# A change to a kernel

A Trainium2 kernel in Tile. Each change is traced through the code before it is run; then its result is given, and at the end why.

## The inputs

From the reference program:

~~~python
D_MODEL = 1024
BATCH = 1
SEQ = 512
DEPTH = 1
N_META = 16
POOL_WIDTH = D_MODEL
POOL_GROUPS = 4
POOL_GROUP_DIM = POOL_WIDTH // POOL_GROUPS
POOL_WINDOWS = (2, 4, 8, 16)
SSM_EXPAND = 2
D_INNER = SSM_EXPAND * D_MODEL
SSM_HEAD_DIM = 64
SSM_HEADS = D_INNER // SSM_HEAD_DIM
SSM_GROUPS = 8
HEADS_PER_GROUP = SSM_HEADS // SSM_GROUPS
D_STATE = 128
CONV_WIDTH = 4
CHUNK = 128
D_XBC = D_INNER + 2 * SSM_GROUPS * D_STATE
D_FF = 4 * D_MODEL
N_BRANCHES = 2
EPS = 1e-5
OFF_POOL = 0
OFF_Z = OFF_POOL + POOL_WIDTH
OFF_XBC = OFF_Z + D_INNER
OFF_DT = OFF_XBC + D_XBC
OFF_GATE = OFF_DT + SSM_HEADS
IN_COLS = OFF_GATE + N_BRANCHES * D_MODEL
kernel_name = "hybrid_pool_ssd_gated_parallel"
_drawn_inputs = setup_inputs
def setup_inputs(seed: int = 0) -> dict:
    key = jax.random.key(seed)
    ks = jax.random.split(key, 24)
    f32 = jnp.float32
    nrm = lambda k, shape, s: jax.random.normal(k, shape, f32) * s
    dt_init = jnp.exp(jax.random.uniform(ks[9], (DEPTH, SSM_HEADS), f32, np.log(1e-3), np.log(1e-1)))
    return {
        "x": nrm(ks[0], (BATCH, SEQ, D_MODEL), 1.0),
        "meta_tokens": nrm(ks[1], (N_META, D_MODEL), 1.0),
        "mix_norm_w": 1.0 + nrm(ks[2], (DEPTH, D_MODEL), 0.02),
        "w_in": nrm(ks[3], (DEPTH, D_MODEL, IN_COLS), D_MODEL ** -0.5),
        "b_gate": nrm(ks[4], (DEPTH, N_BRANCHES * D_MODEL), 0.02),
        "pool_w_group": nrm(ks[5], (DEPTH, POOL_GROUPS, POOL_GROUP_DIM, POOL_GROUP_DIM), POOL_GROUP_DIM ** -0.5),
        "pool_scale": 1.0 + nrm(ks[6], (DEPTH, POOL_WIDTH), 0.02),
        "w_pool_up": nrm(ks[7], (DEPTH, POOL_WIDTH, D_MODEL), POOL_WIDTH ** -0.5),
        "conv_w": nrm(ks[8], (DEPTH, CONV_WIDTH, D_XBC), CONV_WIDTH ** -0.5),
        "conv_b": nrm(ks[10], (DEPTH, D_XBC), 0.02),
        "dt_bias": dt_init + jnp.log(-jnp.expm1(-dt_init)),
        "a_log": jnp.log(jax.random.uniform(ks[11], (DEPTH, SSM_HEADS), f32, 1.0, 16.0)),
        "d_skip": 1.0 + nrm(ks[12], (DEPTH, SSM_HEADS), 0.02),
        "ssd_norm_w": 1.0 + nrm(ks[13], (DEPTH, D_INNER), 0.02),
        "w_ssd_out": nrm(ks[14], (DEPTH, D_INNER, D_MODEL), D_INNER ** -0.5),
        "w_o": nrm(ks[15], (DEPTH, D_MODEL, D_MODEL), D_MODEL ** -0.5),
        "mlp_norm_w": 1.0 + nrm(ks[16], (DEPTH, D_MODEL), 0.02),
        "w_ff1": nrm(ks[17], (DEPTH, D_MODEL, D_FF), D_MODEL ** -0.5),
        "w_ff2": nrm(ks[18], (DEPTH, D_FF, D_MODEL), 0.5 * D_FF ** -0.5),
        "final_norm_w": 1.0 + nrm(ks[19], (D_MODEL,), 0.02),
    }
def setup_inputs(seed=0):
    import zlib
    import numpy as np
    out = dict(_drawn_inputs(seed))
    spreads = {}
    factors = {'mix_norm_w': 3.344,
     'b_gate': 8.0,
     'pool_scale': 6.852,
     'conv_b': 24.968,
     'd_skip': 64.0,
     'ssd_norm_w': 48.392,
     'mlp_norm_w': 16.776,
     'final_norm_w': 8.091}
    for name, (base, spread) in spreads.items():
        noise = np.random.default_rng([zlib.crc32(name.encode()), seed]).standard_normal(out[name].shape)
        drawn = base * np.exp(spread * noise) if base else spread * noise
        out[name] = __import__('jax').numpy.asarray(drawn.astype(out[name].dtype))
    for name, factor in factors.items():
        out[name] = (out[name] * factor).astype(out[name].dtype)
    return out
~~~

## The kernel

This version passes the check below. Parts that the changes do not touch are left out, as marked.

~~~python
from contextlib import ExitStack, nullcontext
import numpy as np
import concourse.bass as bass
from concourse import mybir
from concourse._compat import with_exitstack
from concourse.masks import make_identity
F32 = mybir.dt.float32
F32R = mybir.dt.float32r
AF = mybir.ActivationFunctionType
ALU = mybir.AluOpType
P = 128
D = 1024
SEQ = 512
NM = 16
L = SEQ + NM
# ... lines 16 to 18 left out
R = 4
HEADS = 32
# ... lines 21 to 46 left out
def kernel_body(ctx: ExitStack, tc, xT, x, w, f1, f2, vec, fnw, out):
    nc = tc.nc
    act, dve, pe, pool = nc.scalar, nc.vector, nc.tensor, nc.gpsimd
    const = ctx.enter_context(tc.tile_pool(name="const", bufs=1, side="left"))
# ... lines 51 to 54 left out
    nblk = [0]
    def block_tiles():
        b = nblk[0]
        nblk[0] += 1
        return (b, wp.tile([P, 1024], F32, tag="raw", name=f"raw{b}", bufs=3),
                wp.tile([P, 1024], F32R, tag="whi", name=f"whi{b}"),
                wp.tile([P, 1024], F32R, tag="wlo", name=f"wlo{b}"))
    def block_load(t, c):
        nc.sync.dma_start(t[1][:, c], w[t[0], :, c])
    def block_part(t, c):
        block_load(t, c)
        block_split(t, c)
    def block_split(t, c):
        b, raw, hi, lo = t
        act.copy(hi[:, c], raw[:, c])
        split_end[0] = dve.tensor_tensor(lo[:, c], raw[:, c], hi[:, c].bitcast(F32), op=ALU.subtract)
    split_end = [None]
    def block():
        t = block_tiles()
        block_part(t, slice(0, 1024))
        return t[2:]
    def raw_block():
        b = nblk[0]
        nblk[0] += 1
        t = wp.tile([P, 1024], F32, tag="raw", name=f"raw{b}", bufs=3)
        nc.sync.dma_start(t, w[b])
        return t
    def split_form(src, c, name):
        hi = wp.tile([P, 1024], F32R, tag="whi", name=f"whi{name}")
        lo = wp.tile([P, 1024], F32R, tag="wlo", name=f"wlo{name}")
        act.copy(hi[:, c], src[:, c])
        dve.tensor_tensor(lo[:, c], src[:, c], hi[:, c].bitcast(F32), op=ALU.subtract)
        return hi, lo
    def units():
        while True:
            hi, lo = block()
            for j in range(NK):
                yield hi[:, j * P : (j + 1) * P], lo[:, j * P : (j + 1) * P]
    def mm3s(ps, pairs, first=True, last=True):
        for n, ((ah, al), (bh, bl)) in enumerate(pairs):
            pe.matmul(ps, ah, bh, start=first and n == 0, stop=False)
            pe.matmul(ps, ah, bl, start=False, stop=False)
        for n, ((ah, al), (bh, bl)) in enumerate(pairs):
            pe.matmul(ps, al, bh, start=False, stop=last and n == len(pairs) - 1)
    ident = const.tile([P, P], F32, name="ident")
    make_identity(nc, ident)
    ones_r = const.tile([P, P], F32R, name="ones_r")
    ones_f = const.tile([P, P], F32, name="ones_f")
    dve.memset(ones_f, 1.0)
    dve.tensor_copy(ones_r, ones_f)
    tri = const.tile([P, P], F32, name="tri")
    pool.affine_select(out=tri, in_=ones_f, compare_op=ALU.is_ge, fill=0.0, base=0,
                       pattern=[[1, P]], channel_multiplier=-1)
    sel = const.tile([P, 2, P], F32, name="sel")
    dve.tensor_copy(sel[:, 0, :], ident[:, P - 1 : P].to_broadcast([P, P]))
    dve.tensor_copy(sel[:, 1, :], ident[:, NM - 1 : NM].to_broadcast([P, P]))
    eps = const.tile([P, 1], F32, name="eps")
    dve.memset(eps, EPS)
    vs = const.tile([P, V_N], F32, name="vs")
    nc.scalar.dma_start(vs, vec)
# ... lines 115 to 124 stand in the diff
    ul = [up.tile([P, 64 + SEQ], F32R, name=f"ul{k}")[:, 64 - NM :] for k in range(NK)]
    gc_stack = ExitStack()
    gc = gc_stack.enter_context(tc.tile_pool(name="gc", bufs=2, side="left", reuse_waits="tile"))
    m1p = ctx.enter_context(tc.tile_pool(name="m1p", bufs=1, side="right", reuse_waits="tile"))
    m1 = [m1p.tile([P, SEQ], F32, tag=f"m1_{d}", name=f"m1_{d}") for d in range(NK)]
    def psum2(name):
        return psa.tile([P, 1024], F32, tag="mm", name=name)
    def psum1(name):
        return psb.tile([P, 512], F32, tag="s", name=name)
    def proj_step(outs, k, wblk, rhs):
        wh, wl = (t[:, k * P : (k + 1) * P] for t in wblk)
        for o, c in outs:
            pe.matmul(o, wh, rhs[0][k][:, c], start=k == 0, stop=False)
            pe.matmul(o, wh, rhs[1][k][:, c], start=False, stop=False)
        for o, c in outs:
            pe.matmul(o, wl, rhs[0][k][:, c], start=False, stop=k == NK - 1)
    def proj(outs, wblk, rhs):
        for part in range(2):
            for k in range(NK):
                wt = wblk[part][:, k * P : (k + 1) * P]
                for o, c in outs:
                    pe.matmul(o, wt, rhs[0][k][:, c], start=part == 0 and k == 0, stop=part == 1 and k == NK - 1)
                    if part == 0:
                        pe.matmul(o, wt, rhs[1][k][:, c], start=False, stop=False)
    def wide(ps, skip=0):
        h = (L - skip) // 2
        runs = [(ps[:, 512 - h : 512], slice(skip, skip + h)),
                (ps[:, 512 : 512 + h], slice(skip + h, L))]
        return runs, ps[:, 512 - h : 512 + h]
    def narrow(ps):
        return [(ps, slice(NM, L))]
    pre_stack = ExitStack()
    pre = pre_stack.enter_context(tc.tile_pool(name="pre", bufs=1, side="right"))
    xt = [pre.tile([P, L], F32, name=f"xt{k}") for k in range(NK)]
    xh = [pre.tile([P, 64 + SEQ], F32R, name=f"xh{k}")[:, 64 - NM :] for k in range(NK)]
    xl = [pre.tile([P, 64 + SEQ], F32R, name=f"xl{k}")[:, 64 - NM :] for k in range(NK)]
    pre.tile([P, 24], F32, name="x_pad")
    rsb = pre.tile([P, L], F32, name="rsb")
    q = pre.tile([P, L], F32, name="q")
    X, U = (xh, xl), (uh, ul)
    H = HEADS
    HF = (slice(0, HALF), slice(HALF, L))
    pdt = [psum1(f"pdt{i}") for i in range(2)]
    pB, pC = psum2("px0_16"), psum2("px0_24")
    (runsB, viewB), (runsC, viewC) = wide(pB), wide(pC, NM - 4)
    b = nblk[0]
    nblk[0] += 1
    wdt = pre.tile([P, NK, H], F32, name="wdt")
    wB, wC = block_tiles(), block_tiles()
    e32 = pre.tile([P, 2 * H], F32, name="e32")[:, :H]
    dve.tensor_tensor(e32, ident[:, :H], ident[:, H : 2 * H], op=ALU.add)
    for c in (2, 3):
        dve.tensor_tensor(e32, e32, ident[:, c * H : (c + 1) * H], op=ALU.add)
    for n in range(WARM):
        pe.matmul(pdt[1].rearrange("p (a b) -> p a b", a=4), ones_r,
                  ones_r.unsqueeze(1).to_broadcast([P, 4, P]), start=True, stop=True)
    def x_load(k):
        nc.sync.dma_start(xt[k], xT[:, k, :])
    def x_split(k):
        act.activation(xh[k], xt[k], AF.Copy, scale=col(V_MIX, k))
        dve.scalar_tensor_tensor(xl[k], xt[k], col(V_MIX, k), xh[k].bitcast(F32),
                                 op0=ALU.mult, op1=ALU.subtract)
    def dt_step(kb):
        for i, run in enumerate(HF):
            for c in range(4):
                k = kb + c
                pe.matmul(pdt[i][c * H : (c + 1) * H, :HALF], wdt[:, k, :], xt[k][:, run],
# ... lines 192 to 197 left out
    for t in (wB, wC):
        block_part(t, slice(0, 256))
# ... lines 200 to 203 left out
    for t in (wB, wC):
        block_part(t, slice(256, 512))
    bc_step(1)
    def square(k):
        if k == 0:
            act.activation(q, xt[k], AF.Square)
        else:
            s = pre.tile([P, L], F32, tag="sq", name=f"sq{k}", bufs=2)
            act.activation(s, xt[k], AF.Square)
            dve.tensor_tensor(q, q, s, op=ALU.add)
    for k in range(2, NK):
        if k > 2:
            x_load(k)
        x_split(k)
        if k == 2:
            nc.sync.dma_start(wdt.rearrange("p k h -> p (k h)"), w[b, :, : NK * H])
            dve.tensor_tensor(wdt, wdt, vs[:, V_MIX : V_MIX + NK].unsqueeze(2).to_broadcast([P, NK, H]), op=ALU.mult)
        if k == 4:
            for t in (wB, wC):
                block_part(t, slice(512, 1024))
        bc_step(k)
        if k % 4 == 3:
            dt_step(k - 3)
        square(k - 2)
    dts_ = pre.tile([P, L], F32, name="dtp")
    for i, run in enumerate(HF):
        act.copy(dts_[:, run], pdt[i][:, :HALF])
    pdv = psum1("pdv")
    for o, n, at in ((0, P, lambda c: NM + c * P), (P, NM, lambda c: 0)):
        for c in range(4):
            pe.matmul(pdv[c * H : (c + 1) * H, o : o + n], e32, dts_[:, at(c) : at(c) + n], start=True, stop=True)
    for k in (NK - 2, NK - 1):
        square(k)
    def col_sums(name, qt, n2, tags, bufs=1):
        qh = n2.tile(list(qt.shape), F32R, tag=tags[0], name=f"qh{name}", bufs=bufs)
        ql = n2.tile(list(qt.shape), F32R, tag=tags[1], name=f"ql{name}", bufs=bufs)
        act.copy(qh, qt)
        dve.tensor_tensor(ql, qt, qh.bitcast(F32), op=ALU.subtract)
        return qh, ql
    NT = L // 6
    pn = psum1("pn1")
    for c in range(6):
        pe.matmul(pn[:NT, c : c + 1], q[:, c * NT : (c + 1) * NT], ones_f[:, :1], start=True, stop=True)
    rs = pre.tile([NT, 6], F32, name="rs")
    rsh = pre.tile([NT, 6], F32R, name="rsh")
    rsl = pre.tile([NT, 6], F32R, name="rsl")
    act.activation(rs, pn[:NT, :6], AF.Sqrt, bias=eps[:NT], scale=1.0 / D)
    dve.reciprocal(rs, rs)
    dve.tensor_copy(rsh, rs)
    dve.tensor_tensor(rsl, rs, rsh.bitcast(F32), op=ALU.subtract)
    dg = []
    for t, name in ((rsh, "dgh"), (rsl, "dgl")):
        d = pre.tile([NT, 6, NT], F32R, tag="sq", name=name, bufs=2)
        dve.tensor_tensor(d, ident[:NT, :NT].unsqueeze(1).to_broadcast([NT, 6, NT]),
                          t.bitcast(F32).unsqueeze(2).to_broadcast([NT, 6, NT]), op=ALU.mult)
        dg.append(d)
    for i in range(2):
        pb = psum1(f"pb1_{i}")
        c = slice(3 * i, 3 * i + 3)
        for n in range(2):
            pe.matmul(pb[:, : 3 * NT], ones_r[:NT], dg[n][:, c, :].rearrange("p a b -> p (a b)"),
                      start=n == 0, stop=n == 1)
        act.copy(rsb[:, i * HALF : (i + 1) * HALF], pb[:, :HALF])
    dts = ExitStack()
    dp = dts.enter_context(tc.tile_pool(name="dp", bufs=1, side="right"))
# ... lines 269 to 274 stand in the diff
        dve.tensor_tensor(v[r, :P], pdv[r, :P], rsb[r, NM + c * P : NM + (c + 1) * P], op=ALU.mult)
    dve.tensor_tensor(v[:, P:], pdv[:, P : P + NM], rsb[:, :NM], op=ALU.mult)
    act.activation(e, v, AF.Abs, bias=col(V_DTB, 0))
    act.activation(e, e, AF.Exp, scale=-1.0)
    ea = dp.tile([P, 1], F32, name="ea")
    act.activation(ea, col(V_AL, 0), AF.Exp)
    dve.tensor_scalar(s, e, 2.0, None, op0=ALU.add)
    dve.reciprocal(s, s)
    dve.tensor_tensor(s, s, e, op=ALU.mult)
    dve.tensor_tensor(s2, s, s, op=ALU.mult)
    dve.tensor_scalar(pl, s2, 1.0 / 15, None, op0=ALU.mult)
    for k in range(6, 0, -1):
        dve.scalar_tensor_tensor(pl, pl, 1.0 / (2 * k + 1), s2, op0=ALU.add, op1=ALU.mult)
    dve.scalar_tensor_tensor(pl, pl, 1.0, s, op0=ALU.add, op1=ALU.mult)
    dve.tensor_scalar(v, v, col(V_DTB, 0), 0.0, op0=ALU.add, op1=ALU.max)
    dve.scalar_tensor_tensor(dt, pl, 2.0, v, op0=ALU.mult, op1=ALU.add)
    dve.tensor_scalar(v, dt, ea, -1.0, op0=ALU.mult, op1=ALU.mult)
    for c in (slice(0, P), slice(P, W)):
        n = c.stop - c.start
        dve.tensor_tensor_scan(acs[:, c], ones_f[:, :n], v[:, c], 0.0, op0=ALU.mult, op1=ALU.add)
    acs_d = dram.tile([H, SEQ], F32, name="acs_d")
    for c in range(4):
        nc.gpsimd.dma_start(acs_d[:, c * P : (c + 1) * P], acs[c * H : (c + 1) * H, :P])
    def dt_out():
# ... lines 299 to 314 stand in the diff
    u_d = [dram.tile([P, 2 * TN], F32, name=f"u_d{k}") for k in range(NK)]
    def norm_u():
        for k in range(NK):
            dve.scalar_tensor_tensor(xt[k], xt[k], col(V_MIX, k), rsb, op0=ALU.mult, op1=ALU.mult)
            nc.gpsimd.dma_start(u_d[k], xt[k][:, SKIP:])
            act.copy(uh[k], xt[k])
            dve.tensor_tensor(ul[k], xt[k], uh[k].bitcast(F32), op=ALU.subtract)
    def conv(dst, src, ct):
        n = dst.shape[-1]
        e = src.shape[-1] - n
        act.activation(dst, src[:, e:], AF.Identity, bias=col(V_CB, ct), scale=col(V_CW, ct * 4 + 3))
        for j in range(1, 4):
            o = max(0, j - e)
            dve.scalar_tensor_tensor(dst[:, o:], src[:, e + o - j : e + n - j],
                                     col(V_CW, ct * 4 + 3 - j), dst[:, o:], op0=ALU.mult, op1=ALU.add)
        act.activation(dst, dst, AF.Silu)
    def group_tiles(g):
        xc = gc.tile([P, 2, L], F32, tag="xc", name=f"xc{g}")
        bt = gc.tile([P, L], F32, tag="bt", name=f"bt{g}")
        ct = gc.tile([P, SEQ], F32, tag="ct", name=f"ct{g}")
        zt = gc.tile([P, 2, SEQ], F32, tag="zt", name=f"zt{g}", bufs=1)
        return xc, bt, ct, zt
    def first_raw(name, ps, skip):
        r = pre.tile([P, L - skip], F32, tag="raw0", name=f"raw0_{name}", bufs=4)
        act.copy(r, ps)
        dve.tensor_tensor(r, r, rsb[:, skip:], op=ALU.mult)
        return r
    def group_proj(g, cur, gate=None):
        first = g == 0
        xc, bt, ct, zt = cur
        for dst, t, skip in ((bt, 16 + g, 0), (ct, 24 + g, NM - 4), (xc[:, 0, :], 2 * g, 0),
                             (xc[:, 1, :], 2 * g + 1, 0)):
            if first and (dst is bt or dst is ct):
                view = viewB if dst is bt else viewC
            else:
                runs, view = wide(psum2(f"px{g}_{t}"), skip)
                proj(runs, block(), X if first else U)
            conv(dst, first_raw(t, view, skip) if first else view, t)
            yield
        if gate is not None:
            gate_pool(gate)
            yield
        ps = psum2(f"pz{g}")
        for i in range(2):
            with tc.issue_after(done[0].ins) if g == 1 else nullcontext():
                wt = block()
            proj(narrow(ps[:, i * SEQ : (i + 1) * SEQ]), wt, X if first else U)
        zf = zt.rearrange("p i t -> p (i t)")
        if first:
            dve.tensor_tensor(zt, ps.rearrange("p (i t) -> p i t", i=2),
                              rsb[:, NM:].unsqueeze(1).to_broadcast([P, 2, SEQ]), op=ALU.mult)
            act.activation(zf, zf, AF.Silu)
        else:
            act.activation(zf, ps, AF.Silu)
        yield
    def bc(ap, n):
        return ap.unsqueeze(len(ap.shape)).to_broadcast(list(ap.shape) + [n])
    def ssd(g, cur):
        xc, bt, ct, zt = cur
        hs = slice(R * g, R * g + R)
        tok = lambda c: slice(NM + c * P, NM + (c + 1) * P)
        ctok = lambda c: slice(c * P, (c + 1) * P)
        flat = lambda t: t.rearrange("p r d -> p (r d)")
# ... lines 378 to 397 stand in the diff
                for i in range(2):
                    o = c * 256 + i * P
                    pe.transpose(pt[:, o : o + P], xc[:, i, tok(2 * b + c)], ident)
            dve.tensor_tensor(xdt[:, 2 * b : 2 * b + 2, :, :],
# ... lines 402 to 409 stand in the diff
        for j in range(2):
            js = slice(64 * j, 64 * j + 64)
            act.activation(eb[js, :, :], ap[js, :, j, :], AF.Exp)
        dm = abc.rearrange("p r (c l) -> p r c l", c=4)
        for r in range(R):
            for c in range(4):
                if r < 2:
                    act.activation(dm[:, r, c, :], dm[:, r, c, :], AF.Relu, scale=-1.0,
                                   bias=dtok[:, 1, c, R * g + r : R * g + r + 1])
                else:
                    dve.tensor_scalar(dm[:, r, c, :], dm[:, r, c, :], dtok[:, 1, c, R * g + r : R * g + r + 1],
                                      0.0, op0=ALU.subtract, op1=ALU.min)
        def decay():
            act.activation(abc[:, :2], abc[:, :2], AF.Exp, scale=-1.0)
            return act.activation(abc[:, 2:], abc[:, 2:], AF.Exp)
        if g < G - 1:
            done[g] = decay()
        yield
        pc = psum1(f"pcb{g}")
        for c in range(4):
            pe.matmul(pc[:, c * P : (c + 1) * P], bt[:, tok(c)], ct[:, ctok(c)], start=True, stop=True)
        cbm = gs.tile([P, 4, P], F32, tag="cbm", name=f"cbm{g}")
        dve.tensor_tensor(cbm, pc.rearrange("p (c l) -> p c l", c=4),
# ... lines 433 to 450 stand in the diff
                                          op=ALU.mult)
        yield
        yt = gs.tile([P, 2, SEQ], F32, tag="yt", name=f"yt{g}")
        for i in range(2):
            po = psum1(f"po{g}_{i}")
            for c in range(4):
                pe.matmul(po[:, c * P : (c + 1) * P],
                          flat(st[c])[:, i * P : (i + 1) * P], ct[:, ctok(c)], start=True, stop=True)
            py = psum1(f"py{g}_{i}")
            for c in range(4):
                for j in range(2):
                    r = 2 * i + j
                    pe.matmul(py[64 * j : 64 * j + 64, c * P : (c + 1) * P],
                              xdt[:, c, r, :], dm[:, r, c, :], start=True, stop=True)
            y = yt[:, i, :]
            dve.tensor_tensor(y, po, eb[:, i, :], op=ALU.mult)
            dve.tensor_tensor(y, y, py, op=ALU.add)
            dve.scalar_tensor_tensor(y, xc[:, i, NM:], col(V_DS, 2 * g + i), y,
                                     op0=ALU.mult, op1=ALU.add)
            dve.tensor_tensor(y, y, zt[:, i, :], op=ALU.mult)
            yield
        sq = gs.tile([P, 2, SEQ], F32, tag="eb", name=f"sqg{g}")
        squared[g] = act.activation(sq, yt, AF.Square)
        dve.tensor_tensor(sq[:, 0, :], sq[:, 0, :], sq[:, 1, :], op=ALU.add)
        qh, ql = col_sums(f"g{g}", sq[:, 0, :], gs, ("qh", "ql"))
        yield
        pn = psum1(f"png{g}")
        pe.matmul(pn, ones_r, qh, start=True, stop=False)
        pe.matmul(pn, ones_r, ql, start=False, stop=True)
        rs = gs.tile([P, SEQ], F32, tag="cbm", name=f"rs{g}")
        act.activation(rs, pn, AF.Sqrt, bias=eps, scale=1.0 / 256)
        for c in range(4):
            dve.reciprocal(rs[:, ctok(c)], rs[:, ctok(c)])
        yield
        for i in range(2):
            y = yt[:, i, :]
            dve.scalar_tensor_tensor(y, y, col(V_SN, 2 * g + i), rs, op0=ALU.mult, op1=ALU.mult)
            yh = yp.tile([P, SEQ], F32R, tag="yh", name=f"yh{g}_{i}")
            yl = yp.tile([P, SEQ], F32R, tag="yl", name=f"yl{g}_{i}")
            act.copy(yh, y)
            dve.tensor_tensor(yl, y, yh.bitcast(F32), op=ALU.subtract)
            ys.append((yh, yl))
        yield
    done, abc_load, masked, y_first, squared, b_meta, x_decayed = {}, {}, {}, {}, {}, {}, {}
    def weave(a, b, n):
        end = object()
        a = [a]
        while a or b:
            for s in [a] + [b] * n:
                if s and next(s[0], end) is end:
                    s.pop(0)
    def gate_pool(d, first=False):
        ps = psum2(f"pgp{d}")[:, :SEQ]
        proj(narrow(ps), block(), X if first else U)
        if first:
            dve.tensor_tensor(m1[d], ps, rsb[:, NM:], op=ALU.mult)
        act.activation(m1[d], m1[d] if first else ps, AF.Sigmoid, bias=col(V_BG, d))
    cur = group_tiles(0)
    gp0 = group_proj(0, cur)
# ... lines 510 to 518 left out
    gs = gc_stack.enter_context(tc.tile_pool(name="gs", bufs=1, side="left", reuse_waits="tile"))
# ... lines 520 to 524 left out
    def ssd_out(d, ps, ks):
        wh, wl = block()
        cs = [slice(n * P, (n + 1) * P) for n in range(len(ks))]
        mm3s(ps, [((wh[:, c], wl[:, c]), ys[k]) for c, k in zip(cs, ks)])
    def out_half():
        for dd in range(4):
            ps = psum2(f"pso{dd}")
            for i in range(2):
                ssd_out(2 * dd + i, ps[:, i * SEQ : (i + 1) * SEQ], range(8))
                act.copy(acc[2 * dd + i], ps[:, i * SEQ : (i + 1) * SEQ])
                yield
    def out_part():
        def get(n):
            t = block_tiles()
            block_load(t, slice(0, 1024))
            with tc.issue_after(b_meta[G - 1].ins) if n == 1 else nullcontext():
                act.copy(t[2], t[1])
            with tc.issue_after(x_decayed[G - 1].ins) if n == 1 else nullcontext():
                dve.tensor_tensor(t[3], t[1], t[2].bitcast(F32), op=ALU.subtract)
            return t
        def pieces():
            blocks = [get(0), get(1)]
            for n in range(6):
                t = blocks[n] if n < 2 else get(n)
                for j in range(NK):
                    c = slice(j * P, (j + 1) * P)
# ... lines 551 to 554 left out
        def add(ps, d):
            dve.tensor_tensor(acc[d], acc[d], ps, op=ALU.add)
# ... lines 557 to 561 left out
        for o in ((0, 0), (1, 0), (0, 1)):
            for d in range(2):
                for n, (a, b) in enumerate(late[d]):
                    pe.matmul(ps[d], a[o[0]], b[o[1]], start=False, stop=o[1] == 1 and n == 1)
            yield
        for d in range(2):
            add(ps[d], d)
        for d in range(2, NK):
            ps = psum2(f"psp{d}")[:, :SEQ]
            part(ps, d, range(8, 14))
            add(ps, d)
# ... lines 573 to 577 left out
    one, two = slice(0, TN), slice(TN, 2 * TN)
# ... lines 579 to 581 left out
    assert len(sets) == f1.shape[0] + f2.shape[0]
# ... lines 583 to 586 left out
    def weight_sums():
        t = sets.pop(0)
        src = {"f1": f1, "f2": f2}[t[0]][t[1]]
        o = {n: wsum[(*t, n)] for n in SUMS[t[0]]}
        put = nc.gpsimd.dma_start
        put(o["t1"], src[B11])
        put(o["s3"], src[B12])
        put(o["t1"], src[B12], accum_op=ALU.add)
        end = put(o["s3"], src[B22], accum_op=ALU.add)
        if "t2" in o:
            put(o["t2"], o["t1"])
            put(o["t2"], src[B22], accum_op=ALU.add)
            put(o["t4"], o["t2"])
            end = put(o["t4"], src[B21], accum_op=ALU.add)
# ... lines 601 to 608 left out
    def sums_of_u(k, g):
# ... lines 610 to 614 left out
        with tc.issue_after(masked[g].ins):
            dve.tensor_tensor(a[:, one], a[:, two], a[:, one], op=ALU.subtract)
            dve.tensor_tensor(a[:, two], b[:, two], a[:, two], op=ALU.subtract)
            dve.tensor_tensor(b[:, two], b[:, two], a[:, one], op=ALU.subtract)
            dve.tensor_tensor(b[:, one], b[:, one], b[:, two], op=ALU.subtract)
        yield
        for src, n in ((a, "13"), (b, "42")):
# ... lines 622 to 624 left out
            with tc.issue_after((y_first if n == "13" else squared)[g].ins):
                act.copy(hi, src)
            dve.tensor_tensor(lo, src, hi.bitcast(F32), op=ALU.subtract)
# ... lines 628 to 649 left out
    def pool_tile(t):
        win = WIN[t // 2]
        ps = psum2(f"pp{t}")
        skip = min(NM - win, NM - 4)
# ... lines 654 to 656 left out
        act.copy(u[:, skip:], view)
        return averaged(t, u)
    def averaged(t, u):
        win = WIN[t // 2]
        s, wdt, lo_ = u, 1, min(NM - win, NM - 4)
        while wdt < win:
            o = gp.tile([P, L], F32, tag="pw", name=f"pw{t}_{wdt}")
            lo2 = lo_ + wdt
            dve.tensor_tensor(o[:, lo2:], s[:, lo2:], s[:, lo_ : L - wdt], op=ALU.add)
            s, lo_, wdt = o, lo2, 2 * wdt
        dve.scalar_tensor_tensor(u[:, NM:], s[:, NM:], 1.0 / win, u[:, NM:],
                                 op0=ALU.mult, op1=ALU.subtract)
        return t, u
    def pooled_halves(t, s, copied=None):
        ph = gp.tile([P, SEQ], F32R, tag="ph", name=f"ph{t}", bufs=3)
        pl_ = gp.tile([P, SEQ], F32R, tag="pl", name=f"pl{t}", bufs=3)
        with tc.issue_after(copied.ins) if copied is not None else nullcontext():
            act.copy(ph, s[:, NM:])
        dve.tensor_tensor(pl_, s[:, NM:], ph.bitcast(F32), op=ALU.subtract)
        return ph, pl_
    def pool_pair(p, behind=None):
        a1, a2 = raw_block(), raw_block()
        sm = tf.tile([P, 1024], F32, tag="sm", name=f"sm{p}")
        h1, h2, both = slice(0, 512), slice(512, 1024), slice(0, 1024)
        fa = split_form(a1, both, f"A{p}")
        with tc.issue_after(behind.ins) if behind is not None else nullcontext():
            dve.tensor_tensor(sm[:, h1], a2[:, h1], a2[:, h2], op=ALU.add)
        dve.tensor_tensor(sm[:, h2], sm[:, h1], a1[:, h1], op=ALU.subtract)
        fs = split_form(sm, both, f"S{p}")
        dve.tensor_tensor(a1[:, h1], a1[:, h1], a2[:, h1], op=ALU.subtract)
        dve.tensor_tensor(a1[:, h2], a1[:, h2], sm[:, h2], op=ALU.subtract)
        fd = split_form(a1, both, f"D{p}")
        fb = split_form(a2, h2, f"B{p}")
# ... lines 690 to 692 left out
        c1, c2 = slice(SKIP, SKIP + TN), slice(SKIP + TN, L)
# ... lines 694 to 708 left out
        act.copy(r1[:, c1], x)
        product(y, fa, 1, u1, True, True, 4)
        dve.tensor_tensor(r1[:, c1], r1[:, c1], y, op=ALU.add)
        product(x, fs, 1, form("42", two), False, False)
        act.copy(r1[:, c2], x)
        product(z, fs, 0, form("13", one), True, False)
        copied[p] = act.copy(r2[:, c2], z)
        product(x, fd, 0, form("13", two), False, False)
        dve.tensor_tensor(r2[:, c2], r2[:, c2], x, op=ALU.add)
        product(z, fd, 1, u2, False, True, 4)
        dve.tensor_tensor(r1[:, c2], r1[:, c2], z, op=ALU.add)
        first = averaged(2 * p, r1)
        product(x, fb, 1, form("42", one), False, True)
        act.copy(r2[:, c1], x)
        return [first, averaged(2 * p + 1, r2)]
    def pool_mix(gi, pooled, wgb):
        ps = [psum1(f"pg{gi}_{j}") for j in range(2)]
        wh, wl = wgb
        for j in range(2):
            os = [(gi % 2) * 512 + k * 256 + j * P for k in range(2)]
            mm3s(ps[j], [((wh[:, o : o + P], wl[:, o : o + P]), pooled[k]) for k, o in enumerate(os)])
        for j in range(2):
# ... lines 731 to 733 left out
            mixed[:] = [act.activation(h, ps[j], AF.Copy, scale=col(V_PS, t)),
                        dve.scalar_tensor_tensor(l, ps[j], col(V_PS, t), h.bitcast(F32),
                                                 op0=ALU.mult, op1=ALU.subtract)]
            yps[t] = (h, l)
    def gate_ssd(d):
        ps = psum1(f"pgs{d}")
        proj(narrow(ps), block(), U)
        gt = gtp.tile([P, SEQ], F32, tag="gt", name=f"gs{d}")
        act.activation(gt, ps, AF.Sigmoid, bias=col(V_BG, NK + d))
        return gt
    T = {i: tf.tile([P, 2 * TN], F32R, name="t{}{}{}".format(*i)) for i in t_d}
# ... lines 745 to 751 left out
    for d in range(NK):
        ps = psum1(f"psl{d}")
        mm3s(ps, [(next(un), ys[k]) for k in (14, 15)])
        dve.tensor_tensor(acc[d], acc[d], ps, op=ALU.add)
# ... lines 756 to 777 left out
    T1, T2 = slice(0, 256), slice(256, 512)
    F = {}
    def halves(names, src, hi, lo, cs):
        act.copy(hi[:, cs], src)
        dve.tensor_tensor(lo[:, cs], src, hi[:, cs].bitcast(F32), op=ALU.subtract)
        for n, name in enumerate(names):
            c = slice(cs.start + 256 * n, cs.start + 256 * (n + 1))
# ... lines 785 to 795 left out
    def factors(d):
# ... lines 797 to 803 left out
        dve.tensor_tensor(s12[:, T1], a1[:, T2], a2[:, T2], op=ALU.subtract)
        dve.tensor_tensor(s12[:, T2], s12[:, T1], a1[:, T1], op=ALU.subtract)
        dve.tensor_tensor(s43[:, T1], a2[:, T1], s12[:, T2], op=ALU.add)
        dve.tensor_tensor(s43[:, T2], a1[:, T1], a1[:, T2], op=ALU.subtract)
# ... lines 808 to 810 left out
        for names, t, name, lo in ((("S1", "S2"), s12, "sa", ls[0]), (("A12", "A22"), a2, "a2", ls[1]),
                                   (("S4", "S3"), s43, "sb", ls[2])):
            hi = mgp.tile([P, SEQ], F32R, name=f"{name}h{k}")
            halves([(n, k) for n in names], t, hi, lo, slice(0, SEQ))
# ... lines 815 to 821 left out
    def split(src):
# ... lines 823 to 825 left out
        splits.append((act.copy(hi, src),
                       dve.tensor_tensor(lo, src, hi.bitcast(F32), op=ALU.subtract)))
        return hi, lo
    nsplit, splits = [0], []
    def wo_sum(o, a, b):
        for i in range(2):
            dve.tensor_tensor(woq[o, i], woq[a, i], woq[b, i], op=ALU.add)
    ks = [2 * gi + i for gi in POOL_ORDER for i in range(2)]
    first = []
    for n, d in enumerate(MERGE):
        with ExitStack() as st:
            if n == 1:
                for i in mixed:
                    st.enter_context(tc.issue_after(i.ins))
# ... lines 840 to 847 left out
        cs = [slice(k * P, (k + 1) * P) for k in ks]
        mm3s(ps, [((wh[:, c], wl[:, c]), yps[k]) for c, k in zip(cs, ks)])
        dve.tensor_tensor(acc[d], acc[d], gts[n], op=ALU.mult)
        dve.tensor_tensor(m1[d], m1[d], ps, op=ALU.mult)
        dve.tensor_tensor(acc[d], acc[d], m1[d], op=ALU.add)
# ... lines 853 to 872 left out
    def wo_prod(ps, name, wts, start, stop, ts=(0, 1)):
        for low in range(2):
            for t in ts:
                for b, wt in enumerate(wts):
# ... lines 877 to 884 left out
    def onto(T, half, pst, op, t=None):
        cs = slice(half * 512, (half + 1) * 512)
        if t is None:
            o = ht[:, 2 * T : 2 * T + 2, cs]
            src = pst.rearrange("p (t d) -> p t d", t=2)
        else:
            o, src = ht[:, 2 * T + t, cs], pst
        added[0] = dve.tensor_tensor(o, o, src, op=op)
    added = [None]
    ADD, SUB = ALU.add, ALU.subtract
    junk = m1[3]
    def square_sums(T, half):
        cs = slice(half * 512, (half + 1) * 512)
        for t in (2 * T, 2 * T + 1):
            act.activation(junk, ht[:, t, cs], AF.Square, accum_out=ssum[:, t, half : half + 1])
    def turn(pts, T, half, ts=(0, 1)):
        for kk in range(4):
            k = 4 * half + kk
            for t in ts:
                o = (kk % 2) * 256 + t * P
                pe.transpose(pts[kk // 2][:, o : o + P], ht[:, 2 * T + t, k * P : (k + 1) * P], ident)
    low_end = [None]
    def turned(pts, T, half):
        for kk in range(4):
            k = 4 * half + kk
            src = pts[kk // 2][:, (kk % 2) * 256 : (kk % 2) * 256 + 256]
            o = slice(256 * T, 256 * T + 256)
            act.activation(vh[k][:, o], src, AF.Copy, scale=col(V_MN, k))
            low_end[0] = dve.scalar_tensor_tensor(vl[k][:, o], src, col(V_MN, k), vh[k][:, o].bitcast(F32),
                                                  op0=ALU.mult, op1=ALU.subtract)
        for kk in range(0 if half else 4):
            k = 4 * half + kk
# ... lines 917 to 945 left out
    pt = banks("ptA")
    turn(pt, 0, 0)
    onto(1, 1, alpha, SUB)
    turned(pt, 0, 0)
# ... lines 950 to 953 left out
    pt = [pp[:, :512], pp[:, 512:]]
    turn(pt, 1, 1)
    turned(pt, 1, 1)
# ... lines 957 to 960 left out
    pt = banks("ptC")
    turn(pt, 0, 1)
    turned(pt, 0, 1)
# ... lines 964 to 971 left out
    def ff1_part(p, ks, first, last):
        ps, wh, wl = p
        cs = [slice(k * P, (k + 1) * P) for k in ks]
# ... lines 975 to 994 left out
    be = fa.tile([P, 4], F32, name="be")
# ... lines 996 to 999 left out
    def quarter(name, src):
        t = qp.tile([P, 1024], F32, tag="quarter", name=name)
        nc.sync.dma_start(t, src)
# ... lines 1003 to 1028 left out
    def ff1_operands():
        seq = [(n, m) for n in range(PLAIN, 16) for m in ff1_order(n)]
        for a in range(0, len(seq), 2):
            raw = wp.tile([P, 1024], F32, tag="raw", name=f"rawf{a}", bufs=3)
            for i, (n, m) in enumerate(seq[a : a + 2]):
                c, h = divmod(n - PLAIN, 2)
                q = {"b11": B11, "b22": B22, "b21": B21}
                src = f1[c, q[m]] if m in q else wsum["f1", c, m]
                nc.sync.dma_start(raw[:, 512 * i : 512 * (i + 1)], src[:, 512 * h : 512 * (h + 1)])
# ... lines 1038 to 1042 left out
    def factor(name):
        T = {"A11": T1, "A12": T1, "A22": T2}
# ... lines 1045 to 1048 left out
    def sums_of_v(k):
# ... lines 1050 to 1055 left out
        with tc.issue_after(second_half.ins):
            dve.tensor_tensor(v32[k + 4], vh[k + 4].bitcast(F32), vl[k + 4].bitcast(F32), op=ALU.add)
        a11, a21, a12, a22 = (v32[kk][:, t] for kk in (k, k + 4) for t in (T1, T2))
        s1, s2, s4, s3 = (v2[n // 2][:, 256 * (n % 2) : 256 * (n % 2 + 1)] for n in range(4))
        dve.tensor_tensor(s1, a21, a22, op=ALU.subtract)
        dve.tensor_tensor(s2, s1, a11, op=ALU.subtract)
        dve.tensor_tensor(s4, a12, s2, op=ALU.add)
        dve.tensor_tensor(s3, a11, a21, op=ALU.subtract)
        for i, names in enumerate((("S1", "S2"), ("S4", "S3"))):
            src = v2[i]
            h = m1p.tile([P, SEQ], F32R, tag=f"m1_{2 * k + i}", name=f"vsh{k}_{i}")
            l = vf.tile([P, SEQ], F32R, tag=f"v{k + 4 * i}", name=f"vsl{k}_{i}")
            act.copy(h, src)
            dve.tensor_tensor(l, src, h.bitcast(F32), op=ALU.subtract)
            for j, name in enumerate(names):
                V[name, k] = (h[:, 256 * j : 256 * (j + 1)], l[:, 256 * j : 256 * (j + 1)])
    def ff1_pair(n):
# ... lines 1073 to 1086 left out
        for m in ff1_order(n):
            if m == "b11":
# ... lines 1089 to 1091 left out
                else:
                    act.copy(q[0], c)
            elif m == "b21":
                multiply(o, "A12", True, True)
                if n % 2:
                    act.copy(q[0], o)
                else:
                    dve.tensor_tensor(q[0], q[0], o, op=ADD)
            elif m == "t1":
                multiply(o, "S1", True, False)
                act.copy(q[3], o)
# ... lines 1103 to 1119 left out
    def left_factors(n, r):
# ... lines 1121 to 1125 left out
        act.copy(hh[:, :m, :], r[:, :m, :])
        dve.tensor_tensor(hl[:, :m, :], r[:, :m, :], hh[:, :m, :].bitcast(F32), op=ALU.subtract)
# ... lines 1128 to 1130 left out
        dve.tensor_tensor(q[1], q[3], q[1], op=ALU.subtract)
        dve.tensor_tensor(q[3], q[2], q[3], op=ALU.subtract)
        dve.tensor_tensor(q[2], q[1], q[2], op=ALU.subtract)
        dve.tensor_tensor(q[0], q[0], q[2], op=ALU.add)
        act.copy(hh[:, 3:, :], r)
        dve.tensor_tensor(hl[:, 3:, :], r, hh[:, 3:, :].bitcast(F32), op=ALU.subtract)
    def prod(ps, c, seg, wt, first, last, ts=(0, 1)):
        hh, hl = hids[c]
        for low in range(2):
            for t in ts:
                st = slice(t * P, (t + 1) * P)
                for p in range(2):
                    m = wt[low][:, p * 512 : (p + 1) * 512]
                    pe.matmul(ps[t], hh[:, p, seg, st], m, start=bool(first and not low and p == 0),
                              stop=bool(last and low and p == 1), skip_group_check=True)
                    if not low:
                        pe.matmul(ps[t], hl[:, p, seg, st], m, start=False, stop=False, skip_group_check=True)
# ... lines 1148 to 1155 left out
    def finish(t, n):
# ... lines 1157 to 1160 left out
        dve.tensor_scalar(rt[:, 0:1], fs[:, t, n - 2 : n - 1], 1.0 / D, be[:, t : t + 1], op0=ALU.mult, op1=ALU.add)
# ... lines 1162 to 1166 left out
        dve.tensor_scalar(o[:, 384:], o[:, 384:], rt, None, op0=ALU.mult)
# ... lines 1168 to 1171 left out
    dve.tensor_tensor(m2, ssum[:, :, 0], ssum[:, :, 1], op=ALU.add)
    dve.tensor_scalar(m2, m2, 1.0 / D, EPS, op0=ALU.mult, op1=ALU.add)
    dve.tensor_tensor(be, m2, m2, op=ALU.mult)
    dve.tensor_scalar(be, be, EPS, None, op0=ALU.mult)
# ... lines 1176 to 1237 left out
    for k, half in ((1, 0), (1, 1), (0, 1), (0, 0)):
        wq[k, half] = split(quarter(f"w{k}{half}_", w[nblk[0]]))
# ... lines 1240 to 1243 left out
    for t in range(4):
        T, st = t // 2, slice((t % 2) * P, (t % 2 + 1) * P)
        n = 0
        for half in range(2):
            parts = [(0, 512)] if half == 0 or t < 3 else [(0, 256), (256, 256)]
            for a, m in parts:
                ps = p2v[t] if T == 0 and half == 0 else lastp[:, 512:] if a else (
                    lastp[:, :512] if (t, half) == (3, 0) else psum1(f"pl{t}_{half}"))
                ps = ps[:, a : a + m]
                i = 0
                for k, seg in ((1, (A11, 3)[T]), (0, (A12, A22)[T])):
                    wh, wl = wq[k, half]
                    for p in range(2):
                        x0 = p * 512 + a
                        f = i == 0 and not (T == 0 and half == 0)
                        i += 1
                        for lhs, rhs in ((hh, wh), (hh, wl), (hl, wh)):
                            pe.matmul(ps, lhs[:, p, seg, st], rhs[:, x0 : x0 + m], start=f and lhs is hh and rhs is wh,
                                      stop=i == 4 and lhs is hl, skip_group_check=True)
                cs = slice(half * 512 + a, half * 512 + a + m)
# ... lines 1264 to 1267 left out
                dve.tensor_tensor(outs[t][:, cs], ht[:, t, cs], fw[:, cs], op=ALU.mult)
                n += 1
        finish(t, n)
    assert nblk[0] == w.shape[0], (nblk[0], w.shape)
def _weight_blocks(i):
# ... lines 1273 to 1280 left out
    wdt = w_in[:, OFF_DT : OFF_DT + HEADS].reshape(NK, P, HEADS).transpose(1, 0, 2).reshape(P, NK * HEADS)
    put(np.concatenate([wdt, np.zeros((P, 1024 - NK * HEADS), wdt.dtype)], 1))
# ... lines 1283 to 1318 left out
    def wo(name, i):
        put(rows(w_o, 2 * (name[1] == "2") + i, int(name[2] == "2")))
    def rows(m, k2, half):
        a = m[k2 * 2 * P : (k2 + 1) * 2 * P, half * 512 : (half + 1) * 512]
        return a.reshape(2, P, 512).transpose(1, 0, 2).reshape(P, 1024)
    for n, d in enumerate(MERGE):
# ... lines 1325 to 1331 left out
    def quarter(c, k, half):
        a = [f2[(4 * c + 2 * p + k) * P : (4 * c + 2 * p + k + 1) * P, half * 512 : (half + 1) * 512]
             for p in range(2)]
        return np.concatenate(a, 1)
    def quarters(c):
        return [quarter(c, k, half) for k, half in ((1, 0), (1, 1), (0, 1), (0, 0))]
    def first_quarters(n):
        t = [cols(f1, d * P) for d in range(2 * n, 2 * n + 4)]
        return [np.concatenate([t[2 * i + half][:, 512 * k : 512 * (k + 1)] for i in range(2)], 1)
                for k, half in ((0, 0), (0, 1), (1, 1), (1, 0))]
# ... lines 1342 to 1347 left out
def _vectors(i):
    c = lambda a: a.reshape(-1, P).T
    cw = i["conv_w"][0]
    parts = [
# ... lines 1352 to 1355 left out
        np.tile(i["dt_bias"][0], P // HEADS)[:, None], np.tile(i["a_log"][0], P // HEADS)[:, None],
    ]
    return np.ascontiguousarray(np.concatenate(parts, 1))
def kernel(**inputs):
# ... lines 1360 to 1376 left out
    args = [nc.dram_tensor(n, a.shape, mybir.dt.from_np(a.dtype), kind="ExternalInput").ap()
# ... lines 1378 to 1383 left out
~~~

## The check

Each version is built for the chip and then run in the instruction-level simulator with its race detector on. The run must end, and the outputs must be finite and agree with the reference within bounds. A version can fail by a data race, a semaphore race, a deadlock, NaN or inf, wrong values, a read of memory that it has not written, or a refusal by the build. The simulator fills memory that was never written with NaN and refuses most reads of bytes that still belong to an earlier tile. Tile gives a tile its slot at its first write; tiles of one tag take their slots in the order in which the code first writes them, while other ready work may be reordered; a deadlock over slots is found when the kernel is built.

## Change 1, to the kernel above

~~~diff
--- before.py
+++ after.py
@@ -115,10 +115,14 @@
     def col(off, i, n=P):
         return vs[:n, off + i : off + i + 1]
     dtok = const.tile([P, 2, 4, HEADS], F32, name="dtok")
-    dtm = const.tile([NM, 2, HEADS], F32, name="dtm")
+    M2 = 32 + NM
+    ROWS = (slice(0, NM), slice(32, M2))
+    dtm = const.tile([M2, 2, HEADS], F32, name="dtm")[:, :, : HEADS // 2]
     dec = const.tile([P, 4, HEADS], F32, name="dec")
     cdec = const.tile([P, 4, HEADS], F32, name="cdec")
-    decm = const.tile([NM, HEADS], F32, name="decm")
+    decm = const.tile([M2, HEADS], F32, name="decm")[:, : HEADS // 2]
+    dve.memset(dtm, 0.0)
+    dve.memset(decm, 0.0)
     u_stack = ExitStack()
     up = u_stack.enter_context(tc.tile_pool(name="up", bufs=1, side="left"))
     uh = [up.tile([P, 64 + SEQ], F32R, name=f"uh{k}")[:, 64 - NM :] for k in range(NK)]
@@ -269,6 +273,7 @@
     W = P + NM
     def dtile(name):
         return dp.tile([P, W], F32, name=name)
+    acm = dp.tile([NM, H], F32, name="acm")
     v, e, s, s2, pl, dt, acs = (dtile(n) for n in ("dv", "de", "ds", "ds2", "dpl", "ddt", "dacs"))
     for c in range(4):
         r = slice(c * H, (c + 1) * H)
@@ -299,16 +304,23 @@
         pt = psum1("pt_dt")
         for j, src in enumerate((dt, acs)):
             pe.transpose(pt[:, j * P : (j + 1) * P], src[:, :P], ident)
-            pe.transpose(pt[:NM, 256 + j * H : 256 + (j + 1) * H], src[:H, P:], ident[:H, :H])
+            pe.transpose(pt[:M2, 256 + j * H : 256 + (j + 1) * H],
+                         src[:H, P:].unsqueeze(1).to_broadcast([H, 3, NM]), ident[:H, :H])
         dve.tensor_copy(dtok.rearrange("p a c h -> p (a c h)"), pt[:, :256])
-        dve.tensor_copy(dtm.rearrange("p a h -> p (a h)"), pt[:NM, 256 : 256 + 2 * H])
+        of = lambda t, a: t.rearrange("p (b g a q) -> p b g a q", b=t.shape[-1] // H, a=2, q=2)[:, :, :, a, :]
+        by = lambda t: t.rearrange("p b (g q) -> p b g q", q=2)
+        dve.tensor_copy(acm, pt[:NM, 256 + H : 256 + 2 * H])
+        for a, rows in enumerate(ROWS):
+            dve.tensor_copy(by(dtm[rows]), of(pt[rows, 256 : 256 + 2 * H], a))
         pq = psum1("pq_dt")
         pe.matmul(pq[:, :128], sel[:, 0, :], dtok[:, 1, :, :].rearrange("p c h -> p (c h)"),
                   start=True, stop=True)
-        pe.matmul(pq[:NM, 128 : 128 + H], sel[:NM, 1, :NM], dtm[:, 1, :], start=True, stop=True)
+        pe.matmul(pq[:M2, 128 : 128 + H], sel[:NM, 1, :M2], acm, start=True, stop=True)
         fl = lambda t: t.rearrange("p c h -> p (c h)")
         dve.tensor_tensor(fl(dec), pq[:, :128], fl(dtok[:, 1, :, :]), op=ALU.subtract)
-        dve.tensor_tensor(decm, pq[:NM, 128 : 128 + H], dtm[:, 1, :], op=ALU.subtract)
+        for a, rows in enumerate(ROWS):
+            dve.tensor_tensor(by(decm[rows].unsqueeze(1)), of(pq[rows, 128 : 128 + H], a), by(dtm[rows, 1:2, :]),
+                              op=ALU.subtract)
         act.activation(fl(dec), fl(dec), AF.Exp)
         act.activation(decm, decm, AF.Exp)
         act.activation(fl(cdec), pq[:, :128], AF.Exp)
@@ -378,20 +390,20 @@
         abc = gs.tile([P, R, SEQ], F32, tag="abc", name=f"abc{g}")
         abc_load[g] = nc.gpsimd.dma_start(abc, acs_d[hs, :].partition_broadcast(P))
         xdt = gs.tile([P, 4, R, 64], F32, tag="xdt", name=f"xdt{g}")
-        xdtm = gs.tile([NM, R, 64], F32, tag="xdtm", name=f"xdtm{g}")
+        xdtm = gs.tile([M2, R, 64], F32, tag="xdtm", name=f"xdtm{g}")[:, :2]
         btok = gs.tile([P, 3, P], F32, tag="btok", name=f"btok{g}")
-        btm = gs.tile([NM, P], F32, tag="btm", name=f"btm{g}")
+        btm = gs.tile([M2, P], F32, tag="btm", name=f"btm{g}")
         ptb = psum1(f"ptb{g}")
         for c in range(3):
             pe.transpose(ptb[:, c * P : (c + 1) * P], bt[:, tok(c)], ident)
-        pe.transpose(ptb[:NM, 3 * P :], bt[:, :NM], ident)
+        pe.transpose(ptb[:M2, 3 * P :], bt[:, :NM].unsqueeze(1).to_broadcast([P, 3, NM]), ident)
         act.copy(btok.rearrange("p c n -> p (c n)"), ptb[:, : 3 * P])
-        b_meta[g] = act.copy(btm, ptb[:NM, 3 * P :])
+        b_meta[g] = act.copy(btm, ptb[:M2, 3 * P :])
         pm = psum1(f"ptm{g}")
-        for i in range(2):
-            pe.transpose(pm[:NM, i * P : (i + 1) * P], xc[:, i, :NM], ident)
-        dve.tensor_tensor(xdtm, pm[:NM, :256].rearrange("p (r d) -> p r d", r=R),
-                          bc(dtm[:, 0, hs], 64), op=ALU.mult)
+        pe.transpose(pm[:64, :P], xc[:, :, :32], ident)
+        h2 = slice(2 * g, 2 * g + 2)
+        dve.tensor_tensor(xdtm, pm[:M2, :P].rearrange("p (r d) -> p r d", r=2),
+                          bc(dtm[:, 0, h2], 64), op=ALU.mult)
         for b in range(2):
             pt = psum1(f"ptx{g}_{b}")
             for c in range(2):
@@ -402,8 +414,8 @@
                               pt.rearrange("p (c r d) -> p c r d", c=2, r=R),
                               bc(dtok[:, 0, 2 * b : 2 * b + 2, hs], 64), op=ALU.mult)
         xdd = gs.tile([P, 3, R, 64], F32, tag="xdd", name=f"xdd{g}")
-        xddm = gs.tile([NM, R, 64], F32, tag="xddm", name=f"xddm{g}")
-        dve.tensor_tensor(xddm, xdtm, bc(decm[:, hs], 64), op=ALU.mult)
+        xddm = gs.tile([M2, R, 64], F32, tag="xddm", name=f"xddm{g}")[:, :2]
+        dve.tensor_tensor(xddm, xdtm, bc(decm[:, h2], 64), op=ALU.mult)
         x_decayed[g] = dve.tensor_tensor(xdd, xdt[:, :3, :, :], bc(dec[:, :3, hs], 64), op=ALU.mult)
         eb = gs.tile([P, 2, SEQ], F32, tag="eb", name=f"eb{g}")
         ap = abc.rearrange("p (i j) l -> p i j l", j=2)
@@ -433,18 +445,23 @@
                           tri.unsqueeze(1).to_broadcast([P, 4, P]), op=ALU.mult)
         st = [gs.tile([P, R, 64], F32, tag=f"st{c}", name=f"st{c}_{g}") for c in range(4)]
         pss = [psum1(f"pst{g}_{b}") for b in range(2)]
-        pv = [pss[c // 2][:, (c % 2) * 256 : (c % 2) * 256 + 256] for c in range(4)]
-        pe.matmul(pv[0], btm, flat(xddm), start=True, stop=True)
-        for c in range(3):
-            pe.matmul(pv[c + 1], btok[:, c, :], xdd[:, c, :, :].rearrange("p r d -> p (r d)"),
-                      start=True, stop=True)
-        y_first[g] = st0 = act.copy(flat(st[0]), pv[0])
+        half = (slice(0, 2), slice(2, R))
+        for b, rows in enumerate(ROWS):
+            pe.matmul(pss[b][:, :P], btm[rows], flat(xddm[rows]), start=True, stop=True)
+        for c in range(2):
+            pe.matmul(pss[c][:, P : 3 * P], btok[:, c, :], flat(xdd[:, c, :, :]), start=True, stop=True)
+        for b in range(2):
+            pe.matmul(pss[b][:, 3 * P :], btok[:, 2, :], flat(xdd[:, 2, half[b], :]), start=True, stop=True)
+        for b in range(2):
+            y_first[g] = st0 = act.copy(flat(st[0][:, half[b], :]), pss[b][:, :P])
         if g == G - 1:
             with tc.issue_after(st0.ins):
                 decay()
         for c in range(3):
             dve.tensor_tensor(st[c + 1], st[c], bc(cdec[:, c, hs], 64), op=ALU.mult)
-            dve.tensor_tensor(flat(st[c + 1]), flat(st[c + 1]), pv[c + 1], op=ALU.add)
+            for o, p in ([(st[c + 1], pss[c][:, P : 3 * P])] if c < 2
+                         else [(st[3][:, half[b], :], pss[b][:, 3 * P :]) for b in range(2)]):
+                dve.tensor_tensor(flat(o), flat(o), p, op=ALU.add)
         for rs_ in ((slice(0, 2), slice(2, R)) if g == G - 1 else (slice(0, R),)):
             n = rs_.stop - rs_.start
             masked[g] = dve.tensor_tensor(dm[:, rs_], dm[:, rs_], cbm.unsqueeze(1).to_broadcast([P, n, 4, P]),
~~~

### Trace

1. The hunks, in order.
 - Setup: `M2 = 48`, `ROWS` = partitions 0..15 and 32..47. `dtm` and `decm` become 48-partition tiles viewed over 16 of 32 heads, and both are memset to 0.
 - `dp` pool: new `acm` [16, 32].
 - `dt_out`: the meta transposes give 48 rows in `pt` columns 256..319. `acm` and `dtm` are copied from there, the `pq` matmul uses `acm` and 48 columns of `sel`, and `decm` is formed in two row groups.
 - `ssd` head: `xdtm`, `btm`, `xddm` have 48 partitions. There is one replicated transpose into `ptb` and one joint transpose into `pm[:64, :P]`.
 - State part: two K=16 products, and the columns of the two `pss` banks are laid out anew. `st[0]` comes from two copies and `st[3]` from two adds.

2. Setup. `dtm` viewed is [48, 2, 16], head-pair stride 1, `a` stride 32. `decm` is [48, 16]. The memsets cover exactly the viewed elements, including partitions 16..31, which the later copies and subtractions by row group skip. They start at partition 0 on VectorE in SBUF. Bytes per partition stay 256 and 128, so nothing grows here.

3. `acm`. Who writes it before the matmul? `dve.tensor_copy(acm, pt[:NM, 256 + H : 256 + 2 * H])` does, from the `acs` transpose (j=1 lands at 256+32..319). The copy is [16, 32] to [16, 32]. `dt` and `acs` of the same pool are read in the same function, and the hunk shows no close of the pool between the transposes and the `pq` matmul. It adds 128 bytes per partition. The full pool total cannot be formed from the printed lines, and the growth is small.

4. Meta transposes. The input `src[:H, P:]` is [32, 16], broadcast to [32, 3, 16], which is 48 columns. The output is `pt[:48, 32 columns]`. Output row m holds token m mod 16, so rows 0..15 and 32..47 both hold tokens 0..15. The contraction is 32 partitions against `ident[:H, :H]`, which matches. Does a step-0 middle dimension break the operand rule? The Trainium skill says partitions come from dim 0 and every later dim is an element step along the partition; steps of 16 x 1 and 3 x 0 are such steps. The output starts at partition 0. No printed line constrains the rank of the transposed operand, so this remains a small build risk.

5. Index maps of `of` and `by`. For `pt[rows, 256:320]` the last dim is 64, so b=2, a=2, q=2, g=8. Selecting `a` gives [16, 2, 8, 2] at head 4g+2a+q. `by(dtm[rows])` splits 16 into g=8, q=2, giving [16, 2, 8, 2]. First trip g=0, a=0: heads 0 and 1 go to columns 0 and 1. Middle g=3, a=1: heads 14 and 15 go to columns 6 and 7 of rows 32..47. Last g=7, a=1: heads 30 and 31 go to columns 14 and 15. A reader using `h2 = slice(2*g, 2*g+2)` gets heads 4g, 4g+1 in the low rows and 4g+2, 4g+3 in the high rows. The map is consistent. Each operand has three free dims, and input and output starts are both 0 or both 32.

6. `pq`. `sel[:NM, 1, :M2]` is 1 only on partition 15, so every one of the 48 output rows receives the cumulative value of meta token 15 for all 32 heads. `acm` has full head order, which is what `of(pq[rows, 128:160], a)` expects: b = 32 // 32 = 1, shape [16, 1, 8, 2]. `by(decm[rows].unsqueeze(1))` and `by(dtm[rows, 1:2, :])` have that same shape. One input is PSUM and one SBUF, so the limit of one PSUM tensor input holds. Rows 32..47 of `pq` are written by the 48-column product. The second start=True may clear written bits, but neither group accumulates.

7. Rows 16..31 could carry NaN. `decm` there is 0 from the memset, and `Exp` gives 1. `dtm` there is 0. `pm` rows 16..31 hold `xc` tokens 16..31 of i=0, finite, so `xdtm` is 0 and `xddm` is 0. `btm` rows 16..31 come from the middle copy in `ptb`. Everything read was written, and these rows enter no product.

8. `pm`. `xc[:, :, :32]` is [128, 2, 32], so there are 64 outputs: row 32i + t is channel tile i, token t. Rows 0..15 are i=0 meta tokens and rows 32..47 are i=1 meta tokens. `conv` writes all 528 columns of both `xc[:, i, :]` beforehand. The 128 columns are heads 2i, 2i+1 by 64, matching `dtm` in step 5. `pm[:M2, :P]` reads 48 of the 64 written rows.

9. The K=16 products. For b=0 the operands are `btm[0:16]`, `xddm[0:16]`, into `pss[0][:, :128]`. For b=1 they are `btm[32:48]`, `xddm[32:48]`, into `pss[1][:, :128]`. Both operands of each start at 0 or both at 32, a legal row tile per the Trainium skill's tensor engine page. That page lets different row tiles overlap, and the PSUM page warns that two row tiles in one bank and quadrant collide. Do they share a bank? `psum1` tiles are [128, 512] fp32, 2 KiB each, and two live tiles are distinct, so the two banks differ. The following products contract all 128 partitions and thus occupy every row group, including group 1, so they are no disjoint row tile beside b=1.

10. Bank layout. `pss[0]`: 0..127 meta half 0, 128..383 chunk 0, 384..511 chunk 2 heads 0,1. `pss[1]`: 0..127 meta half 1, 128..383 chunk 1, 384..511 chunk 2 heads 2,3. The spans are disjoint, each fills 512 columns, and every product is start and stop in one. A later start clears bits and not data, so earlier results stay.

11. Readers. `st[0][:, half[b], :]` takes `pss[b][:, :P]`, 128 columns each. In the loop c=0 gives `st[1]` plus `pss[0][:, 128:384]`. c=1 gives `st[2]` plus `pss[1][:, 128:384]`. c=2 adds two halves from columns 384..511. `st[c+1]` thus adds chunk c as the recurrence requires. ScalarE copies beside VectorE or TensorE on one bank are ordered by the framework's bank-level dependencies.

12. Order edges. `y_first[g]` is now the second copy. In the last group `decay()` waits behind it on the same engine, and `decay` is read by no product before it. `b_meta` and `x_decayed` keep their writers. These are edges to earlier work on a queue and form no cycle in the printed lines. Tags `xdtm`, `btm`, `xddm` keep one tile per group, written in code order. The loop names `b`, `p`, `o`, `half` feed no later closure in the printed generator.

13. Weighing. No fault was found. The riskiest new access is the partition-32 product into `pss[1]`, closed by the separate `psum1` tile per `b`. Next come the replicated three-dim transposes, whose only doubt is a builder check that is not visible. The forecast is a pass.

Verdict before the run: it passes the check (chance of passing: 84 in 100).

### Result

The version was refused by the build.

~~~text
AssertionError: matmul: the stationary operand (lhsT) lowers to [[144, 32], [0, 3], [1, 16]], which must be a [K, M] pattern with exactly one free dimension (got 3 dims including the partition dim); slice or rearrange lhsT so its free dims merge (the compiler back end: "RHS AP can only have one free dimension")
  line 1398, in kernel: kernel_body(tc, *args)
  line 532, in kernel_body: dt_out()
  line 307, in dt_out: pe.transpose(pt[:M2, 256 + j * H : 256 + (j + 1) * H],
~~~

## Trying a fix

The message refuses the stationary operand of `pe.transpose` in `dt_out`: partition stride 144 (`W`) over 32 (`H`) partitions, then two free dimensions, 3 copies of step 0 and `NM` = 16 elements. The `to_broadcast([H, 3, NM])` added by the change makes them, and they cannot merge. Two later operands have the same slip: `bt[:, :NM]` broadcast to `[P, 3, NM]`, and `xc[:, :, :32]`, whose two runs of 32 lie `L` = 528 apart. A repair must still fill rows 0..15 and 32..47 from operands with one free dimension. One transpose per output quadrant does that without a staging tile. `dt_out` reads only `ROWS`, so 16 rows each suffice there; `btm` and `xdtm` read all 48 rows, so those transposes take 32 tokens each and leave no unwritten gap.

~~~diff
--- before.py
+++ after.py
@@ -305,6 +305,6 @@
         for j, src in enumerate((dt, acs)):
             pe.transpose(pt[:, j * P : (j + 1) * P], src[:, :P], ident)
-            pe.transpose(pt[:M2, 256 + j * H : 256 + (j + 1) * H],
-                         src[:H, P:].unsqueeze(1).to_broadcast([H, 3, NM]), ident[:H, :H])
+            for rows in ROWS:
+                pe.transpose(pt[rows, 256 + j * H : 256 + (j + 1) * H], src[:H, P:], ident[:H, :H])
         dve.tensor_copy(dtok.rearrange("p a c h -> p (a c h)"), pt[:, :256])
         of = lambda t, a: t.rearrange("p (b g a q) -> p b g a q", b=t.shape[-1] // H, a=2, q=2)[:, :, :, a, :]
@@ -397,9 +397,11 @@
         for c in range(3):
             pe.transpose(ptb[:, c * P : (c + 1) * P], bt[:, tok(c)], ident)
-        pe.transpose(ptb[:M2, 3 * P :], bt[:, :NM].unsqueeze(1).to_broadcast([P, 3, NM]), ident)
+        for a in range(2):
+            pe.transpose(ptb[32 * a : 32 * a + 32, 3 * P :], bt[:, :32], ident)
         act.copy(btok.rearrange("p c n -> p (c n)"), ptb[:, : 3 * P])
         b_meta[g] = act.copy(btm, ptb[:M2, 3 * P :])
         pm = psum1(f"ptm{g}")
-        pe.transpose(pm[:64, :P], xc[:, :, :32], ident)
+        for i in range(2):
+            pe.transpose(pm[32 * i : 32 * i + 32, :P], xc[:, i, :32], ident)
         h2 = slice(2 * g, 2 * g + 2)
         dve.tensor_tensor(xdtm, pm[:M2, :P].rearrange("p (r d) -> p r d", r=2),
~~~

Every changed stationary operand now has one contiguous free run, of 16 or 32 elements. Outputs start at partition 0 or 32, as the `pdv` and `pdt` products already do, and all rows read later are written: `ROWS` of `pt`, and rows 0..63 of `ptb` columns 384..511 and of `pm`. No tile grows. The remaining risks are a builder rule on a transpose that starts at partition 32, and a later fault in the K=16 products. A pass is expected. Chance of passing: 83 in 100.

The patched version was refused by the build.

~~~text
DOES NOT COMPILE: (Matmult: I-692)Source Kernel "kernel:"File "kernel.py",line 308 [INTERNAL_ERROR] [NCC_IBIR151] PSUM partition on transpose matrix multiplication outputs must be 0, got partition 32 instead!
[cut]
~~~

### A second try, on top of the first

The first fault is gone: the one-dimension operands were accepted, but the patch fell short. Its second output slice starts at partition 32, and the back end says that a transpose output must start at PSUM partition 0. The message names line 308, `pe.transpose(pt[rows, ...])`, whose second trip has `rows` = `slice(32, M2)`. The loops on `ptb` and `pm` added by that patch reach partition 32 the same way at `a` = 1 and `i` = 1. The refusal names transpose matmuls; plain fp32 matmuls already write at 32, 64 and 96 in `pdv`. A product with `ident` as the moving operand gives `src.T @ ident`, the same values in the same rows. Replacing all three transposes keeps the layout and needs no staging tile. The remaining printed transposes write all 128 partitions, so they start at 0.

~~~diff
--- before.py
+++ after.py
@@ -306,5 +306,6 @@
             pe.transpose(pt[:, j * P : (j + 1) * P], src[:, :P], ident)
             for rows in ROWS:
-                pe.transpose(pt[rows, 256 + j * H : 256 + (j + 1) * H], src[:H, P:], ident[:H, :H])
+                pe.matmul(pt[rows, 256 + j * H : 256 + (j + 1) * H], src[:H, P:], ident[:H, :H],
+                          start=True, stop=True)
         dve.tensor_copy(dtok.rearrange("p a c h -> p (a c h)"), pt[:, :256])
         of = lambda t, a: t.rearrange("p (b g a q) -> p b g a q", b=t.shape[-1] // H, a=2, q=2)[:, :, :, a, :]
@@ -398,10 +399,10 @@
             pe.transpose(ptb[:, c * P : (c + 1) * P], bt[:, tok(c)], ident)
         for a in range(2):
-            pe.transpose(ptb[32 * a : 32 * a + 32, 3 * P :], bt[:, :32], ident)
+            pe.matmul(ptb[32 * a : 32 * a + 32, 3 * P :], bt[:, :32], ident, start=True, stop=True)
         act.copy(btok.rearrange("p c n -> p (c n)"), ptb[:, : 3 * P])
         b_meta[g] = act.copy(btm, ptb[:M2, 3 * P :])
         pm = psum1(f"ptm{g}")
         for i in range(2):
-            pe.transpose(pm[32 * i : 32 * i + 32, :P], xc[:, i, :32], ident)
+            pe.matmul(pm[32 * i : 32 * i + 32, :P], xc[:, i, :32], ident, start=True, stop=True)
         h2 = slice(2 * g, 2 * g + 2)
         dve.tensor_tensor(xdtm, pm[:M2, :P].rearrange("p (r d) -> p r d", r=2),
~~~

No transpose now starts above partition 0. Each identity product multiplies one finite value by 1 and the rest by 0, so values should agree to fp32 rounding. Each product is complete in itself, so a cleared written-bit loses no sum. Tile sizes and readers stay the same. What remains is a later refusal of a K=16 operand at partition 32 or a value fault in the rearranged state part; a pass is likelier than not. Chance of passing: 86 in 100.

The patched version passed the check.

The run confirms that the patched version builds and agrees with the reference; it was not run on a chip. The patch cures the fault for the check and keeps the 48-row layout. It gives up the single replicated or joint transpose: each becomes two identity products. The halves at partition 0 could have stayed transposes; no run tested them so, and none tested a hunk alone.

## Why change 1 failed

The deciding rule comes from the first message: the stationary operand of a matmul, which the data of a transpose is, may have one free dimension. Before the change, `src[:H, P:]`, `bt[:, :NM]` and `xc[:, i, :NM]` were each a single run.

The first try's run adds a second rule: a transpose must write from PSUM partition 0. The old outputs and the change's own all did; that try's second slices did not. Plain fp32 products may start higher.

On a chip. The build refuses this version, so no program exists and nothing reaches a chip.

On a chip. The build refuses this version, so no program exists and nothing reaches a chip.

The trace in hindsight. Step 4 went wrong. It asked about the pattern, tested it only against the partition rule, and ended "No printed line constrains the rank of the transposed operand". That left a possible refusal unresolved, and step 13 ranked it below a PSUM matter already closed. Step 8 computed `xc[:, :, :32]` as [128, 2, 32] with 64 outputs and never asked whether its dimensions merge. The `bt` transpose got no rank test either.

Assumed without checking: that a legal access pattern is legal in every operand role. The printed code gives a hint, not the rule. Its broadcast matmul operand, `ones_r.unsqueeze(1).to_broadcast([P, 4, P])`, is in the moving position. Stationary ones are single runs such as `flat(st[c])[:, i * P : (i + 1) * P]` and `xdt[:, c, r, :]`.

The first try leaned on a similar carry-over for the output: it cited `pdv` and `pdt`, which plain products write, for its transposes at partition 32, though it also named a builder rule there as a remaining risk. Of the deciding steps, 5, 6 and 10 hold, and the patched version relies on their layout.

To carry over. When a change passes a broadcast or multi-slice view as the data of a `pe.transpose`, or as a matmul's stationary operand, write out its [step, count] pairs and check that the free dimensions merge into one. Check too that a transpose's output starts at PSUM partition 0.
